# Batched matrix product of 1024 pairs of 64 by 64 matrices

A Trainium2 kernel in Tile, and a series of changes to it. Each change is traced through the code, then its result is given.

The kernel multiplies 1024 pairs of 64 by 64 matrices in sixteen steps of 64 matrices, with operands cast to bf16 and sums in fp32. GpSimd transfers load pairs of steps into `a_sb` and `b_sb`, except the first `a`, which comes in as fp32; VectorE transposes 32 by 32 blocks of fp32-sized words, so that each word of `a` carries two neighbouring k values, picked by `u`, and each word of `b` two neighbouring n values of one k. `spread` copies the turned `a` into the diagonal blocks of one of three zeroed `bd` tiles, so that one matmul handles four matrices stacked along the partitions. `products` sums the two `u` halves in PSUM, `evacuate` copies the sums to an `o_sb` tile, and `store` sends that tile out piece by piece while tracing the next loads. Instructions are written in order under `tc.manual_schedule()`, and waits follow from which instructions touch the same tile.

## The reference

~~~python
import numpy as np
def setup_inputs():
    return {
        "a": np.random.randn(1024, 64, 64).astype(np.float32),
        "b": np.random.randn(1024, 64, 64).astype(np.float32),
    }
def reference(a: np.ndarray, b: np.ndarray) -> np.ndarray:
    return np.matmul(a, b).astype(np.float32)
import numpy as _np_drawn
_drawn = setup_inputs
def setup_inputs():
    _np_drawn.random.seed(54678304)
    return _drawn()
~~~

## The kernel

This version passes the check below.

~~~python
from contextlib import ExitStack
import concourse.bass as bass
import concourse.tile as tile
from concourse import bass_utils, mybir
from concourse._compat import with_exitstack
fp32 = mybir.dt.float32
bf16 = mybir.dt.bfloat16
@with_exitstack
def kernel_body(
    ctx: ExitStack,
    tc: tile.TileContext,
    a: bass.AP,
    b: bass.AP,
    out: bass.AP,
):
    nc = tc.nc
    B, M, K = a.shape
    _, _, N = b.shape
    assert (M, K, N) == (64, 64, 64) and B % 128 == 0
    n_t, n_s = B // 64, B // 128
    A_AHEAD = 3
    B_AHEAD = 3
    N_BD = 3
    BESIDE = {
        0: ("a", 3),
        1: ("p", 3),
        2: ("a", 4),
        3: ("p", 4),
        4: ("a", 5),
        5: ("p", 5),
        6: ("a", 6),
        7: ("p", 6),
        8: ("a", 7),
        9: ("p", 7),
    }
    LAST_QUEUE = {0: nc.sync, 2: nc.sync, 4: nc.scalar, 6: nc.sync}
    a_v = a.rearrange("(s g h) (mp v) k -> s h g mp (v k)", h=4, g=32, v=16)
    ap_v = a.rearrange("(s g h) m k -> s h g (m k)", h=4, g=32)
    bp_v = b.rearrange("(s g h) k n -> s h g (k n)", h=4, g=32)
    o_v = out.rearrange("(t gh x) (mo w) n -> t (x mo) gh (w n)", gh=8, x=8, w=4)
    consts = ctx.enter_context(tc.tile_pool(name="consts", bufs=1))
    a_pool = ctx.enter_context(tc.tile_pool(name="a_pool", bufs=A_AHEAD))
    first = ctx.enter_context(tc.tile_pool(name="first", bufs=1))
    b_pool = ctx.enter_context(tc.tile_pool(name="b_pool", bufs=B_AHEAD))
    work = ctx.enter_context(tc.tile_pool(name="work", bufs=2))
    o_pool = ctx.enter_context(tc.tile_pool(name="o_pool", bufs=8))
    t_psum = ctx.enter_context(
        tc.tile_pool(name="t_psum", bufs=4, space=bass.MemoryType.PSUM)
    )
    o_psum = ctx.enter_context(
        tc.tile_pool(name="o_psum", bufs=2, space=bass.MemoryType.PSUM)
    )
    bd_tiles = [
        consts.tile([128, 16, 4, 4, 4, 4], fp32, name=f"at_bd{i}") for i in range(N_BD)
    ]
    warm = consts.tile([128, 2], fp32)
    a_tiles, b_tiles, at_tiles, bbf_tiles = {}, {}, {}, {}
    held = {}
    def store_queue(t, lo):
        return nc.gpsimd if t < n_t - 1 else LAST_QUEUE[lo]
    def load_a(s, hs=range(4)):
        if s not in a_tiles:
            a_tiles[s] = a_pool.tile([128, 4096], bf16, name="a_sb")
        for h in hs:
            nc.gpsimd.dma_start(out=a_tiles[s][32 * h : 32 * h + 32], in_=ap_v[s, h])
    def load_first_a():
        raw = [
            o_pool.tile([128, 8, 4, 64], fp32, name="o_sb")[:].rearrange(
                "p gh w n -> p (gh w n)"
            )
            for _ in range(2)
        ]
        parts = [raw[h % 2][:, 1024 * (h // 2) : 1024 * (h // 2) + 1024] for h in range(4)]
        for h in range(4):
            (nc.scalar if h % 2 else nc.sync).dma_start(out=parts[h], in_=a_v[0, h])
        a_tiles[0] = parts
    def turn_first_a(h):
        if h == 0:
            a_tiles["first"] = first.tile([128, 4, 1024], bf16, name="a_bf")
            at_tiles[0] = work.tile([128, 4, 8, 4, 4, 4], fp32, name="at_sb")
        rows = a_tiles["first"][:, h]
        (nc.scalar.copy if h else nc.vector.tensor_copy)(rows, a_tiles[0][h])
        nc.vector.transpose(
            at_tiles[0][:, h].rearrange("p g w mp vo -> p w vo g mp"),
            rows.bitcast(fp32).rearrange("p (vo w kp) -> p w vo kp", vo=4, w=4),
        )
    def load_pair(s, hs=range(4)):
        if 0 in hs:
            b_tiles[s] = b_pool.tile([128, 4096], bf16, name="b_sb")
        for h in hs:
            nc.gpsimd.dma_start(out=b_tiles[s][32 * h : 32 * h + 32], in_=bp_v[s, h])
    def turn(s, u):
        if u == 0:
            bbf_tiles[s] = work.tile([128, 32, 128], bf16, name="b_bf")
        rows = b_tiles[s][:].bitcast(fp32).rearrange("p (kp u np) -> p u np kp", kp=32, u=2)
        cols = bbf_tiles[s][:].rearrange("p g c -> p (g c)").bitcast(fp32)
        cols = cols.rearrange("p (g u np) -> p u np g", g=32, u=2)
        nc.vector.transpose(cols[:, u], rows[:, u])
    def turn_a(s, half):
        if half == 0:
            at_tiles[s] = work.tile([128, 32, 4, 4, 4], fp32, name="at_sb")
        rows = a_tiles[s][:].bitcast(fp32)
        rows = rows.rearrange("p (mp vo w kp) -> p mp vo w kp", mp=4, vo=4, w=4)
        cols = at_tiles[s][:].rearrange("p g w mp vo -> p mp vo w g")
        nc.vector.transpose(
            cols[:, 2 * half : 2 * half + 2].rearrange("p mp vo w g -> p (mp vo) w g"),
            rows[:, 2 * half : 2 * half + 2].rearrange("p mp vo w kp -> p (mp vo) w kp"),
        )
    def spread(t, hs, copy):
        bd, at_sb = bd_tiles[t % N_BD], at_tiles[t // 2]
        half = slice(16 * (t % 2), 16 * (t % 2) + 16)
        for h in hs:
            rows = slice(32 * h, 32 * h + 32)
            if t < 2:
                for i in range(2):
                    block = 32 * (2 * t + i)
                    copy(
                        bd[rows, 8 * i : 8 * i + 8, :, h, :, :].rearrange(
                            "p g w mp vo -> p (g w) (mp vo)"
                        ),
                        at_sb[block : block + 32, h].rearrange("p g w mp vo -> p (g w) (mp vo)"),
                    )
                continue
            copy(
                bd[rows, :, :, h, :, :].rearrange("p g w mp vo -> p (g w) (mp vo)"),
                at_sb[rows, half].rearrange("p g w mp vo -> p (g w) (mp vo)"),
            )
    def spread_all(t):
        on_act = (2, 3) if t < 2 or t >= n_t - 2 else (3,)
        spread(t, [h for h in range(4) if h not in on_act], nc.vector.tensor_copy)
        spread(t, on_act, nc.scalar.copy)
    def store(t):
        kind, s = BESIDE.get(t, ("", 0))
        load = {"a": load_a, "p": load_pair}.get(kind)
        for i, piece in enumerate(held.pop(t)):
            piece()
            if load:
                load(s, range(2 * i, 2 * i + 2))
    def products(t, g0, n, o_ps, us=(0, 1)):
        bd = bd_tiles[t % N_BD]
        b_bf = bbf_tiles[t // 2][:, 16 * (t % 2) : 16 * (t % 2) + 16]
        split = len(us) == 1
        if t == n_t - 2:
            at_bd = bd[:].rearrange("p g w h mp vo -> p w g (h mp vo)")
            at_bd = at_bd.bitcast(bf16).rearrange("p w g (c u) -> p w g c u", u=2)
            steps = [
                (g, w, u, g % 2)
                for even in range(g0, g0 + n, 2)
                for w in range(4)
                for u in us
                for g in (even, even + 1)
            ]
        else:
            at_bd = bd[:].rearrange("p g (j wl) h mp vo -> p j g (wl h mp vo)", j=2)
            at_bd = at_bd.bitcast(bf16).rearrange("p j g (c u) -> p j g c u", u=2)
            steps = [(g, j, u, None) for g in range(g0, g0 + n) for j in range(2) for u in us]
        for g, w, u, par in steps:
            gl = (g - g0) // 2
            if par is None:
                place = o_ps[:, gl, 2 * (g % 2) + w, :]
                first = gl % 2 == 0 and w == 0 and g % 2 == 0
                final = gl % 2 == 1 and w == 1 and g % 2 == 1
            else:
                place = o_ps[64 * par : 64 * par + 64, gl, w, :]
                first = gl % 2 == 0 and w == 0
                final = gl % 2 == 1 and w == 3
            nc.tensor.matmul(
                place,
                at_bd[:, w, g, :, u],
                b_bf[:, g, 64 * u : 64 * u + 64],
                start=u == 0 and (first or not split),
                stop=u == 1 and (final or not split),
                skip_group_check=split,
            )
    def evacuate(t, g0, n, o_ps, o_sb, copy):
        rows = o_sb[:, g0 // 2 : (g0 + n) // 2]
        if t == n_t - 2:
            copy(rows, o_ps[:])
            return
        rows = rows.rearrange("p gh (j wl) n -> p gh j wl n", j=2)
        o_ps = o_ps[:].rearrange("p gl (par j) n -> p gl par j n", par=2)
        for par in range(2):
            for wl in range(2):
                copy(
                    rows[64 * par : 64 * par + 64, :, :, wl, :],
                    o_ps[64 * wl : 64 * wl + 64, :, par, :, :],
                )
    def multiply(t):
        o_sb = o_pool.tile([128, 8, 4, 64], fp32, name="o_sb")
        def put(lo, n):
            store_queue(t, lo).dma_start(
                out=o_v[t, :, lo : lo + n, :],
                in_=o_sb[:, lo : lo + n].rearrange("p gh w n -> p (gh w n)"),
            )
        act, dve = nc.scalar.copy, nc.vector.tensor_copy
        if t == n_t - 2:
            halves = [o_psum.tile([128, 4, 4, 64], fp32, name="o_ps") for _ in range(2)]
            for u in range(2):
                for half in range(2):
                    products(t, 8 * half, 8, halves[half], (u,))
                    if u == 1:
                        evacuate(t, 8 * half, 8, halves[half], o_sb, act)
        elif t == n_t - 1:
            for g0 in range(0, 16, 4):
                o_ps = t_psum.tile([128, 2, 4, 64], fp32, name="t_ps")
                products(t, g0, 4, o_ps)
                evacuate(t, g0, 4, o_ps, o_sb, dve if g0 % 8 else act)
        else:
            for g0 in (0, 8):
                o_ps = o_psum.tile([128, 4, 4, 64], fp32, name="o_ps")
                products(t, g0, 8, o_ps)
                evacuate(t, g0, 8, o_ps, o_sb, act)
        n = 2 if t == n_t - 1 else 4
        held[t] = [lambda lo=lo: put(lo, n) for lo in range(0, 8, n)]
    with tc.manual_schedule():
        load_first_a()
        nc.vector.memset(warm[:, 0:1], 0.0)
        nc.scalar.copy(warm[:, 1:2], warm[:, 0:1])
        nc.vector.memset(bd_tiles[0][:], 0.0)
        nc.gpsimd.memset(bd_tiles[1][:], 0.0)
        load_pair(0)
        load_a(1)
        load_pair(1)
        nc.gpsimd.memset(bd_tiles[2][:], 0.0)
        load_a(2)
        load_pair(2)
        for h in range(4):
            turn_first_a(h)
        spread_all(0)
        turn(0, 0)
        turn(0, 1)
        spread_all(1)
        turn_a(1, 0)
        turn_a(1, 1)
        spread_all(2)
        turn(1, 0)
        turn(1, 1)
        for t in range(n_t):
            s, half = t // 2, t % 2
            multiply(t)
            if t == 1:
                spread_all(3)
            elif half == 0 and s + 1 < n_s and t:
                turn_a(s + 1, 0)
                turn_a(s + 1, 1)
                spread_all(t + 2)
            elif half and s + 1 < n_s:
                if s + 1 == n_s - 1:
                    spread_all(t + 2)
                turn(s + 1, 0)
                turn(s + 1, 1)
                if s + 1 < n_s - 1:
                    spread_all(t + 2)
            store(t)
_INS = ['a', 'b']
_OUTS = [((1024, 64, 64), 'float32')]
def kernel(**inputs):
    import numpy as _np
    import concourse.bacc as _bacc
    import concourse.tile as _tile
    from concourse import mybir as _mybir
    from concourse.bass_utils import run_bass_kernel_spmd as _run
    nc = _bacc.Bacc("TRN2", target_bir_lowering=False, num_devices=1)
    arrays, args = {}, []
    for name in _INS:
        a = _np.ascontiguousarray(inputs[name])
        if a.dtype.kind in "iu":
            a = a.astype(_np.int64)
        arrays[f"in_{name}_dram"] = a
        args.append(nc.dram_tensor(f"in_{name}_dram", a.shape, _mybir.dt.from_np(a.dtype), kind="ExternalInput").ap())
    for i, (shape, dtype) in enumerate(_OUTS):
        dt = _mybir.dt.from_np(_np.dtype(dtype))
        args.append(nc.dram_tensor(f"out_{i}_dram", shape, dt, kind="ExternalOutput").ap())
    with _tile.TileContext(nc) as tc:
        kernel_body(tc, *args)
    r = _run(nc, [arrays], core_ids=[0])
    got = tuple(r.results[0][f"out_{i}_dram"] for i in range(len(_OUTS)))
    return got[0]
~~~

## The check

Each version is built for the chip and then run in the instruction-level simulator with its race detector on. The run must end, and the outputs must be finite and agree with the reference within bounds. A version can fail by a data race (a PSUM bank conflict among them), a semaphore race, a deadlock, NaN or inf, wrong values, a read of memory that it has not written, or a refusal by the build. The simulator fills memory that was never written with NaN and refuses most reads of bytes that still belong to an earlier tile. Tile gives a tile its slot at its first write; tiles of one tag take their slots in the order in which the code first writes them, while other ready work may be reordered; a deadlock over slots is found when the kernel is built.

## Change 1, to the kernel above

~~~diff
--- before.py
+++ after.py
@@ -31,7 +31,13 @@
         6: ("a", 6),
         7: ("p", 6),
         8: ("a", 7),
-        9: ("p", 7),
+    }
+    HALF_BESIDE = {
+        (9, 0): (14, (0,)),
+        (9, 1): (14, (1,)),
+        (10, 0): (14, (2, 3)),
+        (10, 1): (15, (0, 1)),
+        (11, 0): (15, (2, 3)),
     }
     LAST_QUEUE = {0: nc.sync, 2: nc.sync, 4: nc.scalar, 6: nc.sync}
     a_v = a.rearrange("(s g h) (mp v) k -> s h g mp (v k)", h=4, g=32, v=16)
@@ -89,6 +95,14 @@
             b_tiles[s] = b_pool.tile([128, 4096], bf16, name="b_sb")
         for h in hs:
             nc.gpsimd.dma_start(out=b_tiles[s][32 * h : 32 * h + 32], in_=bp_v[s, h])
+    def load_half(t, hs):
+        if 0 in hs:
+            b_tiles[t, "half"] = b_pool.tile([128, 4096], bf16, name="b_sb")
+        lo = 16 * (t % 2)
+        for h in hs:
+            nc.gpsimd.dma_start(
+                out=b_tiles[t, "half"][32 * h : 32 * h + 16], in_=bp_v[t // 2, h, lo : lo + 16]
+            )
     def turn(s, u):
         if u == 0:
             bbf_tiles[s] = work.tile([128, 32, 128], bf16, name="b_bf")
@@ -134,11 +148,16 @@
         load = {"a": load_a, "p": load_pair}.get(kind)
         for i, piece in enumerate(held.pop(t)):
             piece()
+            if (t, i) in HALF_BESIDE:
+                load_half(*HALF_BESIDE[t, i])
             if load:
                 load(s, range(2 * i, 2 * i + 2))
     def products(t, g0, n, o_ps, us=(0, 1)):
         bd = bd_tiles[t % N_BD]
-        b_bf = bbf_tiles[t // 2][:, 16 * (t % 2) : 16 * (t % 2) + 16]
+        if t >= n_t - 2:
+            b_bf = bbf_tiles[t, "half"][:, 0:16]
+        else:
+            b_bf = bbf_tiles[t // 2][:, 16 * (t % 2) : 16 * (t % 2) + 16]
         split = len(us) == 1
         if t == n_t - 2:
             at_bd = bd[:].rearrange("p g w h mp vo -> p w g (h mp vo)")
@@ -181,7 +200,7 @@
         o_ps = o_ps[:].rearrange("p gl (par j) n -> p gl par j n", par=2)
         for par in range(2):
             for wl in range(2):
-                copy(
+                (nc.vector.tensor_copy if par and t == n_t - 1 else copy)(
                     rows[64 * par : 64 * par + 64, :, :, wl, :],
                     o_ps[64 * wl : 64 * wl + 64, :, par, :, :],
                 )
@@ -192,7 +211,7 @@
                 out=o_v[t, :, lo : lo + n, :],
                 in_=o_sb[:, lo : lo + n].rearrange("p gh w n -> p (gh w n)"),
             )
-        act, dve = nc.scalar.copy, nc.vector.tensor_copy
+        act = nc.scalar.copy
         if t == n_t - 2:
             halves = [o_psum.tile([128, 4, 4, 64], fp32, name="o_ps") for _ in range(2)]
             for u in range(2):
@@ -204,7 +223,7 @@
             for g0 in range(0, 16, 4):
                 o_ps = t_psum.tile([128, 2, 4, 64], fp32, name="t_ps")
                 products(t, g0, 4, o_ps)
-                evacuate(t, g0, 4, o_ps, o_sb, dve if g0 % 8 else act)
+                evacuate(t, g0, 4, o_ps, o_sb, act)
         else:
             for g0 in (0, 8):
                 o_ps = o_psum.tile([128, 4, 4, 64], fp32, name="o_ps")
@@ -240,6 +259,9 @@
             multiply(t)
             if t == 1:
                 spread_all(3)
+            elif t == n_t - 2:
+                turn((n_t - 1, "half"), 0)
+                turn((n_t - 1, "half"), 1)
             elif half == 0 and s + 1 < n_s and t:
                 turn_a(s + 1, 0)
                 turn_a(s + 1, 1)
@@ -247,8 +269,8 @@
             elif half and s + 1 < n_s:
                 if s + 1 == n_s - 1:
                     spread_all(t + 2)
-                turn(s + 1, 0)
-                turn(s + 1, 1)
+                for u in range(2):
+                    turn((n_t - 2, "half") if s + 1 == n_s - 1 else s + 1, u)
                 if s + 1 < n_s - 1:
                     spread_all(t + 2)
             store(t)
~~~

The change replaces the last pair's load with two half loads into new `b_sb` tiles through `load_half`, turns each half separately, and splits the last evacuations by `par` between two engines. Two things are to be checked: whether every partition of a half's `b_sb` tile that `turn` reads has been written in that tile, and whether `bbf_tiles[t, "half"][:, 0:16]` holds the sixteen groups `products` needs.

`load_half` calls `b_pool.tile([128, 4096], bf16, name="b_sb")` when `0 in hs`, so the entry `(9, 0)` opens a new tile under the key `(14, "half")`. Its writers are four transfers to `32 * h : 32 * h + 16`: partitions 0–15, 32–47, 64–79 and 96–111, which are 64 of 128. `b_pool` has `bufs=B_AHEAD`, three slots, and the tiles of pairs 0 to 6 come earlier, so the new tile lies on bytes that an earlier pair filled. At t = 13 `turn((n_t - 2, "half"), 0)` builds `rows` from `b_tiles[s][:]`, all 128 partitions. The transpose thus reads partitions 16–31 of every block, whose bytes still belong to the earlier `b_sb`, and the simulator refuses that read.

The transpose sends partition g of each block of 32 to group g of `b_bf`. The loaded rows land in groups 0–15, exactly `[:, 0:16]`, and the leftover rows land in groups 16–31, outside that slice. The second place holds, so a chip would not be harmed; only the simulator's rule is broken.

Verdict: it reads memory that it has not written, or goes out of bounds.

Result: the version read memory that it had not written, or went out of bounds.

~~~text
RuntimeError: Attempt to read data for sbuf tensor b_sb_1034 (id: 49) accessed memory that's potentially conflicting with
  - b_sb_500 (line 95, id: 31)
~~~

## Change 2, to the kernel above

This one passes the check and is taken as given; a later change starts from it.

~~~diff
--- before.py
+++ after.py
@@ -89,6 +89,13 @@
             b_tiles[s] = b_pool.tile([128, 4096], bf16, name="b_sb")
         for h in hs:
             nc.gpsimd.dma_start(out=b_tiles[s][32 * h : 32 * h + 32], in_=bp_v[s, h])
+    def load_half(t, hs):
+        b_tiles[t, "half"] = b_tiles[n_s - 4 + t % 2]
+        lo = 16 * (t % 2)
+        for h in hs:
+            nc.gpsimd.dma_start(
+                out=b_tiles[t, "half"][32 * h : 32 * h + 16], in_=bp_v[t // 2, h, lo : lo + 16]
+            )
     def turn(s, u):
         if u == 0:
             bbf_tiles[s] = work.tile([128, 32, 128], bf16, name="b_bf")
~~~

## Change 3, to the kernel above

~~~diff
--- before.py
+++ after.py
@@ -21,6 +21,7 @@
     A_AHEAD = 3
     B_AHEAD = 3
     N_BD = 3
+    WIDE = n_t - 4
     BESIDE = {
         0: ("a", 3),
         1: ("p", 3),
@@ -31,9 +32,8 @@
         6: ("a", 6),
         7: ("p", 6),
         8: ("a", 7),
-        9: ("p", 7),
     }
-    LAST_QUEUE = {0: nc.sync, 2: nc.sync, 4: nc.scalar, 6: nc.sync}
+    LAST_BESIDE = {(9, 0): (0, 1), (9, 1): (2,), (10, 0): (3,)}
     a_v = a.rearrange("(s g h) (mp v) k -> s h g mp (v k)", h=4, g=32, v=16)
     ap_v = a.rearrange("(s g h) m k -> s h g (m k)", h=4, g=32)
     bp_v = b.rearrange("(s g h) k n -> s h g (k n)", h=4, g=32)
@@ -56,8 +56,8 @@
     warm = consts.tile([128, 2], fp32)
     a_tiles, b_tiles, at_tiles, bbf_tiles = {}, {}, {}, {}
     held = {}
-    def store_queue(t, lo):
-        return nc.gpsimd if t < n_t - 1 else LAST_QUEUE[lo]
+    def store_queue(t):
+        return nc.gpsimd if t < n_t - 1 else nc.sync
     def load_a(s, hs=range(4)):
         if s not in a_tiles:
             a_tiles[s] = a_pool.tile([128, 4096], bf16, name="a_sb")
@@ -136,6 +136,8 @@
             piece()
             if load:
                 load(s, range(2 * i, 2 * i + 2))
+            if (t, i) in LAST_BESIDE:
+                load_pair(n_s - 1, LAST_BESIDE[t, i])
     def products(t, g0, n, o_ps, us=(0, 1)):
         bd = bd_tiles[t % N_BD]
         b_bf = bbf_tiles[t // 2][:, 16 * (t % 2) : 16 * (t % 2) + 16]
@@ -157,7 +159,10 @@
         for g, w, u, par in steps:
             gl = (g - g0) // 2
             if par is None:
-                place = o_ps[:, gl, 2 * (g % 2) + w, :]
+                if t == n_t - 1:
+                    place = o_ps[g % 2][:, gl, w, :]
+                else:
+                    place = o_ps[:, gl, 2 * (g % 2) + w, :]
                 first = gl % 2 == 0 and w == 0 and g % 2 == 0
                 final = gl % 2 == 1 and w == 1 and g % 2 == 1
             else:
@@ -172,12 +177,36 @@
                 stop=u == 1 and (final or not split),
                 skip_group_check=split,
             )
+    def products_wide(t, g0, o_ps):
+        bd = bd_tiles[t % N_BD]
+        b_bf = bbf_tiles[t // 2][:, 16 * (t % 2) : 16 * (t % 2) + 16]
+        at_bd = bd[:].bitcast(bf16).rearrange(
+            "p g w h mp (vh vl u) -> p g vl w u (h mp) vh", vl=2, u=2
+        )
+        for w in range(8):
+            for par in range(4):
+                for u in range(2):
+                    nc.tensor.matmul(
+                        o_ps[32 * par : 32 * par + 32, w, :],
+                        at_bd[:, g0 + par, w // 4, w % 4, u],
+                        b_bf[:, g0 + par, 64 * u : 64 * u + 64],
+                        start=u == 0,
+                        stop=u == 1,
+                    )
     def evacuate(t, g0, n, o_ps, o_sb, copy):
         rows = o_sb[:, g0 // 2 : (g0 + n) // 2]
         if t == n_t - 2:
-            copy(rows, o_ps[:])
+            copy(rows, o_ps)
             return
         rows = rows.rearrange("p gh (j wl) n -> p gh j wl n", j=2)
+        if t == n_t - 1:
+            for par in range(2):
+                for wl in range(2):
+                    copy[par](
+                        rows[64 * par : 64 * par + 64, :, :, wl, :],
+                        o_ps[par][64 * wl : 64 * wl + 64, :, 0:2, :],
+                    )
+            return
         o_ps = o_ps[:].rearrange("p gl (par j) n -> p gl par j n", par=2)
         for par in range(2):
             for wl in range(2):
@@ -188,28 +217,51 @@
     def multiply(t):
         o_sb = o_pool.tile([128, 8, 4, 64], fp32, name="o_sb")
         def put(lo, n):
-            store_queue(t, lo).dma_start(
+            store_queue(t).dma_start(
                 out=o_v[t, :, lo : lo + n, :],
                 in_=o_sb[:, lo : lo + n].rearrange("p gh w n -> p (gh w n)"),
             )
-        act, dve = nc.scalar.copy, nc.vector.tensor_copy
+        act = nc.scalar.copy
+        both = [act, nc.vector.tensor_copy]
         if t == n_t - 2:
-            halves = [o_psum.tile([128, 4, 4, 64], fp32, name="o_ps") for _ in range(2)]
+            parts = [t_psum.tile([128, 2, 4, 64], fp32, name="t_ps") for _ in range(4)]
             for u in range(2):
-                for half in range(2):
-                    products(t, 8 * half, 8, halves[half], (u,))
+                for q in range(4):
+                    products(t, 4 * q, 4, parts[q], (u,))
                     if u == 1:
-                        evacuate(t, 8 * half, 8, halves[half], o_sb, act)
+                        evacuate(t, 4 * q, 4, parts[q][:], o_sb, act)
         elif t == n_t - 1:
-            for g0 in range(0, 16, 4):
-                o_ps = t_psum.tile([128, 2, 4, 64], fp32, name="t_ps")
-                products(t, g0, 4, o_ps)
-                evacuate(t, g0, 4, o_ps, o_sb, dve if g0 % 8 else act)
+            for q in range(4):
+                pool, name = (t_psum, "t_ps") if q % 2 else (o_psum, "o_ps")
+                o_ps = [pool.tile([128, 2, 4, 64], fp32, name=name) for _ in range(2)]
+                products(t, 4 * q, 4, o_ps)
+                evacuate(t, 4 * q, 4, o_ps, o_sb, both)
+        elif t == WIDE:
+            for g0, n in ((0, 8), (8, 4)):
+                o_ps = o_psum.tile([128, 4, 4, 64], fp32, name="o_ps")
+                products(t, g0, n, o_ps)
+                evacuate(t, g0, n, o_ps[:, 0 : n // 2], o_sb, act)
+            t_ps = t_psum.tile([128, 8, 64], fp32, name="t_ps")
+            products_wide(t, 12, t_ps)
+            wide = o_sb[:, 6:8].rearrange("p gh w n -> p (gh w n)")
+            act(wide, t_ps[:].rearrange("p w n -> p (w n)"))
         else:
             for g0 in (0, 8):
                 o_ps = o_psum.tile([128, 4, 4, 64], fp32, name="o_ps")
                 products(t, g0, 8, o_ps)
                 evacuate(t, g0, 8, o_ps, o_sb, act)
+        if t == WIDE:
+            held[t] = [
+                lambda: put(0, 4),
+                lambda: put(4, 2),
+                lambda: nc.gpsimd.dma_start(
+                    out=out[64 * t + 48 : 64 * t + 64].rearrange(
+                        "x (mo w) n -> (x mo) (w n)", w=8
+                    ),
+                    in_=wide,
+                ),
+            ]
+            return
         n = 2 if t == n_t - 1 else 4
         held[t] = [lambda lo=lo: put(lo, n) for lo in range(0, 8, n)]
     with tc.manual_schedule():
~~~

The change computes four groups of step `WIDE` through `products_wide` with its own store, reassigns PSUM tiles in the last two steps, and spreads the last pair's load over more stores. Two things are to be checked: whether the row order `products_wide` leaves in `wide` matches the `w=8` view of `out`, and whether each `start` in the reassigned `t_ps` and `o_ps` tiles spares unfinished sums.

In the `w=8` view of `out`, matrix row m = 8·mo + w goes to row 8x + mo, and group `12 + par` holds matrices x = 4·par + h. That asks for partition 32·par + 8h + mo. In `bd`, m = 16·mp + 4·vo + (w % 4), and `(vh vl u)` splits vo into 2·vh + vl, so mo = 2·mp + vh and w = 4·vl + (w % 4). `products_wide` fixes vl as `w // 4` and lets columns run over `(h mp) vh`, column 8h + mo, landing at `32 * par`. The rows agree.

The Trainium skill ("PSUM — Partial Sum Buffer") says that a starting matmul clears written-bits over its bank and quadrants and leaves data alone. In `products_wide` and the last step `u` is innermost, so every sum closes before the next `start`. In step `n_t - 2` each `parts[q]` is 2·4·64 fp32, one bank of its own. `start` falls only at gl = 0, w = 0, u = 0, once per 64-partition half, ahead of every other write there. Later u = 0 matmuls overwrite cleared columns, and the u = 1 pass adds without `start`.

Verdict: it passes the check.

Result: the version passed the check.

## Change 4, on top of change 3

~~~diff
--- before.py
+++ after.py
@@ -21,7 +21,7 @@
     A_AHEAD = 3
     B_AHEAD = 3
     N_BD = 3
-    WIDE = n_t - 4
+    WIDE = n_t - 3
     BESIDE = {
         0: ("a", 3),
         1: ("p", 3),
@@ -55,7 +55,7 @@
     ]
     warm = consts.tile([128, 2], fp32)
     a_tiles, b_tiles, at_tiles, bbf_tiles = {}, {}, {}, {}
-    held = {}
+    held, late = {}, {}
     def store_queue(t):
         return nc.gpsimd if t < n_t - 1 else nc.sync
     def load_a(s, hs=range(4)):
@@ -184,15 +184,20 @@
             "p g w h mp (vh vl u) -> p g vl w u (h mp) vh", vl=2, u=2
         )
         for w in range(8):
-            for par in range(4):
+            for pair in range(2):
+                g = g0 + 2 * pair
                 for u in range(2):
                     nc.tensor.matmul(
-                        o_ps[32 * par : 32 * par + 32, w, :],
-                        at_bd[:, g0 + par, w // 4, w % 4, u],
-                        b_bf[:, g0 + par, 64 * u : 64 * u + 64],
+                        o_ps[64 * pair : 64 * pair + 64, w, :],
+                        at_bd[:, g : g + 2, w // 4, w % 4, u],
+                        b_bf[:, g : g + 2, 64 * u : 64 * u + 64],
                         start=u == 0,
                         stop=u == 1,
                     )
+    def evacuate_wide(o_ps, wide, pars, copy):
+        for par in pars:
+            rows = slice(32 * par, 32 * par + 32)
+            copy(wide[rows], o_ps[rows, :, 64 * (par % 2) : 64 * (par % 2) + 64])
     def evacuate(t, g0, n, o_ps, o_sb, copy):
         rows = o_sb[:, g0 // 2 : (g0 + n) // 2]
         if t == n_t - 2:
@@ -237,14 +242,17 @@
                 products(t, 4 * q, 4, o_ps)
                 evacuate(t, 4 * q, 4, o_ps, o_sb, both)
         elif t == WIDE:
-            for g0, n in ((0, 8), (8, 4)):
-                o_ps = o_psum.tile([128, 4, 4, 64], fp32, name="o_ps")
-                products(t, g0, n, o_ps)
-                evacuate(t, g0, n, o_ps[:, 0 : n // 2], o_sb, act)
-            t_ps = t_psum.tile([128, 8, 64], fp32, name="t_ps")
-            products_wide(t, 12, t_ps)
-            wide = o_sb[:, 6:8].rearrange("p gh w n -> p (gh w n)")
-            act(wide, t_ps[:].rearrange("p w n -> p (w n)"))
+            o_ps = o_psum.tile([128, 4, 4, 64], fp32, name="o_ps")
+            t_ps = t_psum.tile([128, 2, 4, 64], fp32, name="t_ps")
+            w_ps = o_psum.tile([128, 8, 128], fp32, name="o_ps")
+            products(t, 0, 8, o_ps)
+            products(t, 8, 4, t_ps)
+            products_wide(t, 12, w_ps)
+            evacuate(t, 0, 8, o_ps, o_sb, act)
+            evacuate(t, 8, 4, t_ps, o_sb, act)
+            wide = o_sb[:, 6:8].rearrange("p gh w n -> p (gh w) n")
+            evacuate_wide(w_ps, wide, (2, 3), act)
+            late[t] = lambda: evacuate_wide(w_ps, wide, (0, 1), nc.vector.tensor_copy)
         else:
             for g0 in (0, 8):
                 o_ps = o_psum.tile([128, 4, 4, 64], fp32, name="o_ps")
@@ -258,7 +266,7 @@
                     out=out[64 * t + 48 : 64 * t + 64].rearrange(
                         "x (mo w) n -> (x mo) (w n)", w=8
                     ),
-                    in_=wide,
+                    in_=wide.rearrange("p w n -> p (w n)"),
                 ),
             ]
             return
@@ -299,6 +307,7 @@
             elif half and s + 1 < n_s:
                 if s + 1 == n_s - 1:
                     spread_all(t + 2)
+                    late[t]()
                 turn(s + 1, 0)
                 turn(s + 1, 1)
                 if s + 1 < n_s - 1:
~~~

The change moves `WIDE` to step `n_t - 3`, multiplies two groups per matmul in `products_wide`, and evacuates the diagonal blocks through `evacuate_wide`, partly deferred in `late`. Two things are to be checked: whether the stationary slice `at_bd[:, g : g + 2, w // 4, w % 4, u]` has an access pattern that the matmul accepts, and whether `late[t]()` fills `wide` before its store is traced.

`bd` has shape `[128, 16, 4, 4, 4, 4]` in fp32, so one group spans 256 words, or 512 bf16 elements. With vl, w and u fixed, the view leaves `(h mp)` and `vh`: vh steps 4 elements with count 2, mp steps 8 with count 4, and h steps 32 with count 4. These merge into 32 columns at step 4. The slice `g : g + 2` adds a dimension of count 2 at step 512. To merge with the columns its step would have to be 32·4 = 128, but the four `w` blocks of 128 elements make up a group. Two free dimensions remain.

The matmul takes its stationary operand as K partitions by M columns with one free dimension. The call with w = 0, pair = 0, u = 0 is therefore refused while `multiply(13)` is traced.

For the second place, `multiply(13)` sets `late[t]`, the branch `s + 1 == n_s - 1` calls `late[t]()`, and `store(t)` ends that same trip. Partitions 64–127 and then 0–63 of `wide` come before the store, so this order is sound, but the build stops ahead of it.

Verdict: the build refuses it.

Result: the version was refused by the build.

~~~text
AssertionError: matmul: the stationary operand (lhsT) lowers to [[8192, 128], [512, 2], [4, 32]], which must be a [K, M] pattern with exactly one free dimension (got 3 dims including the partition dim); slice or rearrange lhsT so its free dims merge (the compiler back end: "RHS AP can only have one free dimension")
  line 336, in kernel: kernel_body(tc, *args)
  line 300, in kernel_body: multiply(t)
  line 250, in multiply: products_wide(t, 12, w_ps)
  line 190, in products_wide: nc.tensor.matmul(
~~~

## Change 5, on top of change 3

~~~diff
--- before.py
+++ after.py
@@ -21,7 +21,7 @@
     A_AHEAD = 3
     B_AHEAD = 3
     N_BD = 3
-    WIDE = n_t - 4
+    WIDE = n_t - 3
     BESIDE = {
         0: ("a", 3),
         1: ("p", 3),
@@ -55,7 +55,7 @@
     ]
     warm = consts.tile([128, 2], fp32)
     a_tiles, b_tiles, at_tiles, bbf_tiles = {}, {}, {}, {}
-    held = {}
+    held, late = {}, {}
     def store_queue(t):
         return nc.gpsimd if t < n_t - 1 else nc.sync
     def load_a(s, hs=range(4)):
@@ -106,11 +106,26 @@
             cols[:, 2 * half : 2 * half + 2].rearrange("p mp vo w g -> p (mp vo) w g"),
             rows[:, 2 * half : 2 * half + 2].rearrange("p mp vo w kp -> p (mp vo) w kp"),
         )
+    def wide_slots(bd):
+        flat = bd[:].rearrange("p g w h mp vo -> p (g w h mp vo)")
+        return flat[:, 3072:].rearrange("p (w g hmv) -> p w g hmv", w=4, g=4)
+    def spread_wide(rows, h, bd, at_sb, copy):
+        copy(
+            bd[rows, 0:12, :, h, :, :].rearrange("p g w mp vo -> p (g w) (mp vo)"),
+            at_sb[rows, 16:28].rearrange("p g w mp vo -> p (g w) (mp vo)"),
+        )
+        copy(
+            wide_slots(bd)[rows, :, :, 16 * h : 16 * h + 16],
+            at_sb[rows, 28:32].rearrange("p g w mp vo -> p w g (mp vo)"),
+        )
     def spread(t, hs, copy):
         bd, at_sb = bd_tiles[t % N_BD], at_tiles[t // 2]
         half = slice(16 * (t % 2), 16 * (t % 2) + 16)
         for h in hs:
             rows = slice(32 * h, 32 * h + 32)
+            if t == WIDE:
+                spread_wide(rows, h, bd, at_sb, copy)
+                continue
             if t < 2:
                 for i in range(2):
                     block = 32 * (2 * t + i)
@@ -180,19 +195,23 @@
     def products_wide(t, g0, o_ps):
         bd = bd_tiles[t % N_BD]
         b_bf = bbf_tiles[t // 2][:, 16 * (t % 2) : 16 * (t % 2) + 16]
-        at_bd = bd[:].bitcast(bf16).rearrange(
-            "p g w h mp (vh vl u) -> p g vl w u (h mp) vh", vl=2, u=2
-        )
+        at_bd = wide_slots(bd).rearrange("p w g hmv -> p w (g hmv)").bitcast(bf16)
+        at_bd = at_bd.rearrange("p w (ghmv vl u) -> p w ghmv vl u", vl=2, u=2)
         for w in range(8):
-            for par in range(4):
+            for pair in range(2):
+                g = g0 + 2 * pair
                 for u in range(2):
                     nc.tensor.matmul(
-                        o_ps[32 * par : 32 * par + 32, w, :],
-                        at_bd[:, g0 + par, w // 4, w % 4, u],
-                        b_bf[:, g0 + par, 64 * u : 64 * u + 64],
+                        o_ps[64 * pair : 64 * pair + 64, w, :],
+                        at_bd[:, w % 4, 64 * pair : 64 * pair + 64, w // 4, u],
+                        b_bf[:, g : g + 2, 64 * u : 64 * u + 64],
                         start=u == 0,
                         stop=u == 1,
                     )
+    def evacuate_wide(o_ps, wide, pars, copy):
+        for par in pars:
+            rows = slice(32 * par, 32 * par + 32)
+            copy(wide[rows], o_ps[rows, :, 64 * (par % 2) : 64 * (par % 2) + 64])
     def evacuate(t, g0, n, o_ps, o_sb, copy):
         rows = o_sb[:, g0 // 2 : (g0 + n) // 2]
         if t == n_t - 2:
@@ -237,14 +256,17 @@
                 products(t, 4 * q, 4, o_ps)
                 evacuate(t, 4 * q, 4, o_ps, o_sb, both)
         elif t == WIDE:
-            for g0, n in ((0, 8), (8, 4)):
-                o_ps = o_psum.tile([128, 4, 4, 64], fp32, name="o_ps")
-                products(t, g0, n, o_ps)
-                evacuate(t, g0, n, o_ps[:, 0 : n // 2], o_sb, act)
-            t_ps = t_psum.tile([128, 8, 64], fp32, name="t_ps")
-            products_wide(t, 12, t_ps)
-            wide = o_sb[:, 6:8].rearrange("p gh w n -> p (gh w n)")
-            act(wide, t_ps[:].rearrange("p w n -> p (w n)"))
+            o_ps = o_psum.tile([128, 4, 4, 64], fp32, name="o_ps")
+            t_ps = t_psum.tile([128, 2, 4, 64], fp32, name="t_ps")
+            w_ps = o_psum.tile([128, 8, 128], fp32, name="o_ps")
+            products(t, 0, 8, o_ps)
+            products(t, 8, 4, t_ps)
+            products_wide(t, 12, w_ps)
+            evacuate(t, 0, 8, o_ps, o_sb, act)
+            evacuate(t, 8, 4, t_ps, o_sb, act)
+            wide = o_sb[:, 6:8].rearrange("p gh w n -> p (gh w) n")
+            evacuate_wide(w_ps, wide, (2, 3), act)
+            late[t] = lambda: evacuate_wide(w_ps, wide, (0, 1), nc.vector.tensor_copy)
         else:
             for g0 in (0, 8):
                 o_ps = o_psum.tile([128, 4, 4, 64], fp32, name="o_ps")
@@ -258,7 +280,7 @@
                     out=out[64 * t + 48 : 64 * t + 64].rearrange(
                         "x (mo w) n -> (x mo) (w n)", w=8
                     ),
-                    in_=wide,
+                    in_=wide.rearrange("p w n -> p (w n)"),
                 ),
             ]
             return
@@ -299,6 +321,7 @@
             elif half and s + 1 < n_s:
                 if s + 1 == n_s - 1:
                     spread_all(t + 2)
+                    late[t]()
                 turn(s + 1, 0)
                 turn(s + 1, 1)
                 if s + 1 < n_s - 1:
~~~

The change moves `WIDE` to step `n_t - 3`, lays its last four groups out w-major in `bd` through `spread_wide`, multiplies two groups per matmul, and defers part of the evacuation to `late`. Two things are to be checked: whether `spread_wide` leaves every off-diagonal block that `products_wide` reads at zero, and whether `evacuate_wide` takes the diagonal blocks of `w_ps` into all of `wide` before its store.

Step 13 uses `bd_tiles[1]`, which `nc.gpsimd.memset(bd_tiles[1][:], 0.0)` zeroes. Twelve groups of 256 words end at 3072, and the last 1024 words are cut by `wide_slots` into 4·4 blocks of 64, the same block borders as in the ordinary layout. `spread` at steps 1, 4, 7 and 10 writes rows 32h at offsets 16h to 16h + 15 of each block, and `spread_wide` writes `16 * h : 16 * h + 16` in the same rows. Every diagonal piece gets new data and every off-diagonal word stays zero.

For one `w`, four groups now lie side by side, so `64 * pair : 64 * pair + 64` is 64 columns at the single step of 4 bf16 elements. Column 32·(par % 2) + 8h + mo lands at partition 32·par + 8h + mo. The moving operand holds two groups, so group `par` is right in the 64 columns from `64 * (par % 2)`, the block that `evacuate_wide` takes. ScalarE copies pars 2 and 3, partitions 64–127. At t = 13 `late[t]()` copies partitions 0–63, ahead of `store(t)` in the same trip.

Verdict: it passes the check.

Result: the version passed the check.

## Change 6, on top of change 5

~~~diff
--- before.py
+++ after.py
@@ -123,9 +123,6 @@
         half = slice(16 * (t % 2), 16 * (t % 2) + 16)
         for h in hs:
             rows = slice(32 * h, 32 * h + 32)
-            if t == WIDE:
-                spread_wide(rows, h, bd, at_sb, copy)
-                continue
             if t < 2:
                 for i in range(2):
                     block = 32 * (2 * t + i)
@@ -195,15 +192,16 @@
     def products_wide(t, g0, o_ps):
         bd = bd_tiles[t % N_BD]
         b_bf = bbf_tiles[t // 2][:, 16 * (t % 2) : 16 * (t % 2) + 16]
-        at_bd = wide_slots(bd).rearrange("p w g hmv -> p w (g hmv)").bitcast(bf16)
-        at_bd = at_bd.rearrange("p w (ghmv vl u) -> p w ghmv vl u", vl=2, u=2)
+        at_bd = bd[:].bitcast(bf16).rearrange(
+            "p g w h mp (vh vl u) -> p g vl w u (h mp) vh", vl=2, u=2
+        )
         for w in range(8):
             for pair in range(2):
                 g = g0 + 2 * pair
                 for u in range(2):
                     nc.tensor.matmul(
                         o_ps[64 * pair : 64 * pair + 64, w, :],
-                        at_bd[:, w % 4, 64 * pair : 64 * pair + 64, w // 4, u],
+                        at_bd[:, g : g + 2, w // 4, w % 4, u],
                         b_bf[:, g : g + 2, 64 * u : 64 * u + 64],
                         start=u == 0,
                         stop=u == 1,
~~~

The change makes `spread` write step `WIDE` in the ordinary layout and has `products_wide` slice two groups at a time from the ordinary view of `bd`. Two things are to be checked: whether the layout that `spread` writes in `bd` is the one `products_wide` reads, and whether the stationary slice `at_bd[:, g : g + 2, w // 4, w % 4, u]` has an access pattern that the matmul accepts.

With the `t == WIDE` branch gone, step 13 reaches the last copy of `spread`, which writes `bd[rows, :, :, h, :, :]` from `at_sb[rows, half]` with `half` equal to groups 16–31. That is the order g, w, h, mp, vo. `products_wide` now views `bd[:]` as `"p g w h mp (vh vl u) -> p g vl w u (h mp) vh"`, the same order with vo split in two. Writer and reader agree at the first place.

In bf16 elements vh steps 4 with count 2, mp steps 8 with count 4 and h steps 32 with count 4, so one group gives 32 columns at step 4. A group is 4·4·4·4 = 256 fp32 words, or 512 bf16 elements, so `g : g + 2` adds count 2 at step 512. One run of 64 columns would need the second group 32·4 = 128 elements after the first. The pattern keeps two free dimensions besides the partitions.

The matmul accepts a stationary operand of K partitions by M columns with exactly one free dimension. The opening call, w = 0, pair = 0, u = 0 inside `multiply(13)`, is refused during the build.

Verdict: the build refuses it.

Result: the version was refused by the build.

~~~text
AssertionError: matmul: the stationary operand (lhsT) lowers to [[8192, 128], [512, 2], [4, 32]], which must be a [K, M] pattern with exactly one free dimension (got 3 dims including the partition dim); slice or rearrange lhsT so its free dims merge (the compiler back end: "RHS AP can only have one free dimension")
  line 348, in kernel: kernel_body(tc, *args)
  line 312, in kernel_body: multiply(t)
  line 262, in multiply: products_wide(t, 12, w_ps)
  line 202, in products_wide: nc.tensor.matmul(
~~~

## Change 7, on top of change 2

~~~diff
--- before.py
+++ after.py
@@ -31,7 +31,13 @@
         6: ("a", 6),
         7: ("p", 6),
         8: ("a", 7),
-        9: ("p", 7),
+    }
+    HALF_BESIDE = {
+        (9, 0): (14, (0,)),
+        (9, 1): (14, (1,)),
+        (10, 0): (14, (2, 3)),
+        (10, 1): (15, (0, 1)),
+        (11, 0): (15, (2, 3)),
     }
     LAST_QUEUE = {0: nc.sync, 2: nc.sync, 4: nc.scalar, 6: nc.sync}
     a_v = a.rearrange("(s g h) (mp v) k -> s h g mp (v k)", h=4, g=32, v=16)
@@ -141,11 +147,16 @@
         load = {"a": load_a, "p": load_pair}.get(kind)
         for i, piece in enumerate(held.pop(t)):
             piece()
+            if (t, i) in HALF_BESIDE:
+                load_half(*HALF_BESIDE[t, i])
             if load:
                 load(s, range(2 * i, 2 * i + 2))
     def products(t, g0, n, o_ps, us=(0, 1)):
         bd = bd_tiles[t % N_BD]
-        b_bf = bbf_tiles[t // 2][:, 16 * (t % 2) : 16 * (t % 2) + 16]
+        if t >= n_t - 2:
+            b_bf = bbf_tiles[t, "half"][:, 0:16]
+        else:
+            b_bf = bbf_tiles[t // 2][:, 16 * (t % 2) : 16 * (t % 2) + 16]
         split = len(us) == 1
         if t == n_t - 2:
             at_bd = bd[:].rearrange("p g w h mp vo -> p w g (h mp vo)")
@@ -188,7 +199,7 @@
         o_ps = o_ps[:].rearrange("p gl (par j) n -> p gl par j n", par=2)
         for par in range(2):
             for wl in range(2):
-                copy(
+                (nc.vector.tensor_copy if par and t == n_t - 1 else copy)(
                     rows[64 * par : 64 * par + 64, :, :, wl, :],
                     o_ps[64 * wl : 64 * wl + 64, :, par, :, :],
                 )
@@ -199,7 +210,7 @@
                 out=o_v[t, :, lo : lo + n, :],
                 in_=o_sb[:, lo : lo + n].rearrange("p gh w n -> p (gh w n)"),
             )
-        act, dve = nc.scalar.copy, nc.vector.tensor_copy
+        act = nc.scalar.copy
         if t == n_t - 2:
             halves = [o_psum.tile([128, 4, 4, 64], fp32, name="o_ps") for _ in range(2)]
             for u in range(2):
@@ -211,7 +222,7 @@
             for g0 in range(0, 16, 4):
                 o_ps = t_psum.tile([128, 2, 4, 64], fp32, name="t_ps")
                 products(t, g0, 4, o_ps)
-                evacuate(t, g0, 4, o_ps, o_sb, dve if g0 % 8 else act)
+                evacuate(t, g0, 4, o_ps, o_sb, act)
         else:
             for g0 in (0, 8):
                 o_ps = o_psum.tile([128, 4, 4, 64], fp32, name="o_ps")
@@ -247,6 +258,9 @@
             multiply(t)
             if t == 1:
                 spread_all(3)
+            elif t == n_t - 2:
+                turn((n_t - 1, "half"), 0)
+                turn((n_t - 1, "half"), 1)
             elif half == 0 and s + 1 < n_s and t:
                 turn_a(s + 1, 0)
                 turn_a(s + 1, 1)
@@ -254,8 +268,8 @@
             elif half and s + 1 < n_s:
                 if s + 1 == n_s - 1:
                     spread_all(t + 2)
-                turn(s + 1, 0)
-                turn(s + 1, 1)
+                for u in range(2):
+                    turn((n_t - 2, "half") if s + 1 == n_s - 1 else s + 1, u)
                 if s + 1 < n_s - 1:
                     spread_all(t + 2)
             store(t)
~~~

The change loads the last pair as two halves through `load_half` into the tiles of earlier pairs, turns each half separately, and splits the last evacuations by `par` between two engines. Two things are to be checked: whether `b_tiles[n_s - 4 + t % 2]` still owns its slot and has been turned before `load_half` overwrites it, and whether all partitions that `turn` reads hold written data.

`n_s - 4 + t % 2` is 4 for t = 14 and 5 for t = 15. With the entry for step 9 gone, the `b_sb` tiles are pairs 0 to 6 on three slots. Pair 6, the last one, is loaded beside step 7 and takes the slot of pair 3, turned at t = 5. Tiles 4 and 5 keep theirs, because the half turns at t = 13 and t = 14 are still accesses of them. `turn(4, ...)` is traced at t = 7, ahead of `load_half(14, ...)` in `store(9)`. `turn(5, ...)` is traced at t = 9, ahead of `load_half(15, ...)` in `store(10)`. The transfers overwrite bytes those transposes read, so they wait for them.

`load_pair` wrote all 128 partitions of both tiles. A half load replaces the first sixteen of each block, and the other sixteen keep the older pair's rows in the same tile, so everything `turn` reads is written. Partition g becomes group g of `b_bf`: with `lo` 0 or 16 the wanted groups arrive at 0–15, which `[:, 0:16]` takes, and the old rows fall in 16–31.

Verdict: it passes the check.

Result: the version passed the check.
